# A change to a kernel

A Trainium2 kernel in Tile. Each change is traced through the code before it is run; then its result is given, and at the end why.

## The inputs

From the reference program:

~~~python
D_MODEL = 1024
BATCH = 1
SEQ = 512
DEPTH = 1
DEC_BATCH = 8
DEC_SEQ = 1
PAST_LEN = 1024
PAGE_SIZE = 128
HEAD_DIM = 64
R_HEADS = 8
R_WIDTH = R_HEADS * HEAD_DIM
DECAY_LORA = 64
ICLR_LORA = 64
GATE_LORA = 128
R_COLS = 3 * R_WIDTH + DECAY_LORA + ICLR_LORA + GATE_LORA
LNX_EPS = 64e-5
CONV_CH = 512
CONV_K = 31
SWA_GROUPS = ((128, 1), (512, 4), (2048, 16))
N_GROUPS = len(SWA_GROUPS)
G_HEADS = 4
A_WIDTH = N_GROUPS * G_HEADS * HEAD_DIM
Q_BLOCK = 128
ATTN_SCALE = HEAD_DIM ** -0.5
N_BRANCH = 3
D_FF = 2816
FFN_K = 3
OFF_R = 0
OFF_C = OFF_R + R_COLS
OFF_Q = OFF_C + 2 * CONV_CH
OFF_K = OFF_Q + A_WIDTH
OFF_V = OFF_K + A_WIDTH
OFF_GATE = OFF_V + A_WIDTH
IN_COLS = OFF_GATE + N_BRANCH * D_MODEL
ALPHA = (2 * DEPTH) ** 0.25
BETA = (8 * DEPTH) ** -0.25
LN_EPS = 1e-5
kernel_name = 'hybrid_rwkv7_conformer_dilated_swa_step'
~~~

The reference program's inputs, by name, type and shape:

~~~text
x_prompt: float32 [1, 512, 1024]
x_sample: float32 [8, 1, 1024]
state_shift: float32 [1, 8, 1, 1792]
state_wkv: float32 [1, 8, 8, 64, 64]
state_conv: float32 [1, 8, 30, 512]
cache_swa_a: float32 [1, 8, 128, 2, 4, 64]
cache_swa_b: float32 [1, 8, 512, 2, 4, 64]
cache_swa_c: float32 [1, 8, 1024, 2, 4, 64]
state_ffn: float32 [1, 8, 2, 5632]
w_in: float32 [1, 1024, 8192]
rwkv_mu: float32 [1, 1792]
rwkv_w0: float32 [1, 512]
rwkv_w_up: float32 [1, 64, 512]
rwkv_a0: float32 [1, 512]
rwkv_a_up: float32 [1, 64, 512]
rwkv_g_up: float32 [1, 128, 512]
rwkv_k_k: float32 [1, 512]
rwkv_k_a: float32 [1, 512]
rwkv_r_k: float32 [1, 8, 64]
rwkv_ln_g: float32 [1, 512]
rwkv_ln_b: float32 [1, 512]
w_rwkv_out: float32 [1, 512, 1024]
conv_dw: float32 [1, 31, 512]
conv_dw_b: float32 [1, 512]
conv_ln_g: float32 [1, 512]
conv_ln_b: float32 [1, 512]
w_conv_out: float32 [1, 512, 1024]
w_attn_out: float32 [1, 256, 1024]
gate_b: float32 [1, 3, 1024]
w_o: float32 [1, 1024, 1024]
ln1_g: float32 [1, 1024]
ln1_b: float32 [1, 1024]
w_ffn_in: float32 [1, 1024, 5632]
ffn_dw: float32 [1, 3, 5632]
ffn_dw_b: float32 [1, 5632]
w_ffn_out: float32 [1, 2816, 1024]
ln2_g: float32 [1, 1024]
ln2_b: float32 [1, 1024]
~~~

## The kernel

This version passes the check below. Parts that the changes do not touch are left out, as marked.

~~~python
import math
from collections import deque
from contextlib import ExitStack
import numpy as np
import concourse.bass as bass
import concourse.tile as tile
from concourse import mybir
F32 = mybir.dt.float32
F32R = mybir.dt.float32r
AF = mybir.ActivationFunctionType
ALU = mybir.AluOpType
AX = mybir.AxisListType
NT = 520
HB = 260
ALPHA = 2.0 ** 0.25
EXPC = math.exp(-0.5)
LN_EPS = 1e-5
GN_EPS = 64e-5
SCALE = 0.125
NEG = -1.0e30
R_ORDER = [12, 13, 4, 5, 6, 7, 0, 1, 2, 3, 8, 9, 10, 11]
G_ORDER = [1, 2, 0]
B_ORDER = [1, 2, 0]
N_EARLY = 0
N_R = 0
Z_ORDER = (R_ORDER[:N_R] + [c for j in range(4) for c in (18 + j, 14 + j)] + R_ORDER[N_R:]
# ... lines 27 to 31 left out
_PP = [('mu', 14), ('w0', 4), ('a0', 4), ('k_k', 4), ('k_a', 4), ('r_k', 4), ('gng', 4), ('gnb', 4),
# ... lines 33 to 38 left out
NPP = _o
# ... lines 40 to 43 left out
    def add(name, a):
        full = np.zeros((128, a.shape[1]), np.float32)
        full[:a.shape[0]] = a
        out.append((name, full))
# ... lines 48 to 77 left out
    def place(lst):
        off, o = {}, 0
        for n, a in lst:
            off[n] = (o, a.shape[1])
            o += a.shape[1]
        return off, np.concatenate([a for _, a in lst], 1).astype(np.float32)
    return place(plain) + place(out)
COFF, CST, ROFF, CSR = make_consts()
NCST, NCSR = CST.shape[1], CSR.shape[1]
IN_SHAPES = {
# ... lines 88 to 93 left out
OUT_SHAPES = {
# ... lines 95 to 100 left out
def build(tc, nc, I, O):
    V, S, T, G = nc.vector, nc.scalar, nc.tensor, nc.gpsimd
    st = ExitStack()
    HP = 1000000
    NZ, NF, NL, NA = 18, 24, 10, 5
    PD, PA, PG = 3, 2, 3
    LOW = 100000
    AHEAD = (0, 5, 8)
    YG = 7
    GT2 = ()
    LQ = nc.gpsimd
    YK, YI, YL, YA = 20, 50, 8, 4
    def hp(more=0):
        return tc.high_priority(HP + more)
    cp = st.enter_context(tc.tile_pool(name="cp", bufs=1))
    wp = st.enter_context(tc.tile_pool(name="wp", bufs=2))
    pool = st.enter_context(tc.tile_pool(name="pool", bufs=NF))
    ph = ExitStack()
    sp = ph.enter_context(tc.tile_pool(name="sp", bufs=2))
    pd = st.enter_context(tc.tile_pool(name="pd", bufs=PD, space=bass.MemoryType.PSUM))
    pf = st.enter_context(tc.tile_pool(name="pf", bufs=3, space=bass.MemoryType.PSUM))
    dr = st.enter_context(tc.tile_pool(name="dr", bufs=2, space=bass.MemoryType.DRAM))
    def t2(name, shape=(128, NT), dt=F32):
        return pool.tile(list(shape), dt, tag="t2", name=name)
    def z2(name, shape=(128, NT), dt=F32):
        return pool.tile(list(shape), dt, tag="z", bufs=NZ, name=name)
    def l2(name, shape=(128, NT), dt=F32):
        return pool.tile(list(shape), dt, tag="l2", bufs=NL, name=name)
    def a2(name, shape=(128, NT), dt=F32):
        return pool.tile(list(shape), dt, tag="a2", bufs=NA, name=name)
    def fg(name):
        return pf.tile([128, 512], F32, tag="fg", bufs=PG, name=name)
    def fl(name):
        return pf.tile([128, 512], F32, tag="fl", bufs=PA, name=name)
    def act(out, in_, func=AF.Copy, **kw):
        return S.activation(out, in_, func, **kw)
    def tt(out, a, b, op):
        return V.tensor_tensor(out, a, b, op=op)
    def stt(out, a, s, b, op0=ALU.mult, op1=ALU.add):
        return V.scalar_tensor_tensor(out, a, s, b, op0=op0, op1=op1)
    def ts(out, a, s1, s2, op0=ALU.mult, op1=ALU.add):
        return V.tensor_scalar(out, a, s1, s2, op0=op0, op1=op1)
    otz, xiz = t2, t2
    H1, J1, H2, J2 = (1,), range(2,8), (0,1), (7,)
    W = ''
# ... lines 146 to 152 left out
    nE1, gate2, nS, NH, NG = 7, 8, 3, 6, 3
    HS = (slice(0, HB), slice(HB, NT))
    def hact(out, ps, *a, **kw):
        for h in range(2):
            act(out[:, HS[h]], ps[h], *a, **kw)
    def htt(out, ps, b):
        for h in range(2):
            tt(out[:, HS[h]], ps[h], b[:, HS[h]], ALU.mult)
    def hstt(x, a, ps):
        for h in range(2):
            stt(x[:, HS[h]], x[:, HS[h]], a, ps[h])
    x_hi = cp.tile([128, 8, NT], F32R, tag="xh", name="x_hi")
    x_lo = cp.tile([128, 8, NT], F32R, tag="xl", name="x_lo")
    pp = cp.tile([128, NPP], F32, name="pp")
    cst = cp.tile([128, NCST], F32, name="cst")
    csr = cp.tile([128, NCSR], F32R, name="csr")
    def cache_pieces():
        for nm, rows, skip, cut in (('a', 127, 1, 127), ('b', 511, 1, 73), ('c', 1024, 0, 64)):
            for b in range(8):
                for r in range(0, rows, cut):
                    yield (O['o_c' + nm][b:b + 1, r * 512:(r + cut) * 512],
                           I['c' + nm][b:b + 1, (skip + r) * 512:(skip + r + cut) * 512])
    pieces = cache_pieces()
    def cache_step(n=1):
        for _ in range(n):
            pc = next(pieces, None)
            if pc is not None:
                nc.sync.dma_start(*pc)
    nload, last_split, quiet = [0], [None], [False]
    def split(hi, lo, src):
        act(hi, src)
        return tt(lo, src, hi.bitcast(F32), ALU.subtract)
    def split1(alloc, name, src):
        hi = alloc(f"{name}h", dt=F32R)
        lo = alloc(f"{name}l", dt=F32R)
        split(hi, lo, src)
        return hi, lo
    def parts(key, alloc, name, src):
        return (src,) if key in W else split1(alloc, name, src)
    def wload(src, n):
        raw = wp.tile([128, 8, 128], F32, tag="raw", bufs=2, name="raw")
        with tc.issue_after(x_load.ins):
            ins = nc.sync.dma_start(raw[:, :n].rearrange("p k m -> p (k m)"), src)
        nload[0] += 1
        if nload[0] > 1 and late:
            with tc.issue_after(ins.ins):
                late.popleft()()
        elif nload[0] > 6:
            with tc.issue_after(ins.ins):
                cache_step(0 if quiet[0] else 3 if nload[0] % 4 == 0 else 1)
        return raw
    def wsplit(raw, n, where=None):
        if where is None:
            where = [[wp.tile([128, 8, 128], F32R, tag=t, name=t) for t in ("whi", "wlo")]]
        ks, k0 = [], 0
        for hi, lo in where:
            m = min(hi.shape[1], n - k0)
            if m > 0:
                last_split[0] = split(hi[:, :m], lo[:, :m], raw[:, k0:k0 + m])
                ks += [(hi[:, k], lo[:, k]) for k in range(m)]
            k0 += m
        return ks
    def wunit(src, n, where=None):
        with hp():
            return wsplit(wload(src, n), n, where)
    def wz(*allocs):
        return [[alloc("wz", (128, 4, 128), F32R) for _ in range(2)] for alloc in allocs]
    late = deque()
    w0 = []
    with hp():
        whi0, wlo0 = [wp.tile([128, 8, 128], F32R, tag=t, name=t) for t in ("whi", "wlo")]
        raw0 = wp.tile([128, 8, 128], F32, tag="raw", bufs=2, name="raw")
# ... lines 225 to 234 left out
    def P(name, i=0, n=1):
        o = PPO[name] + i
        return pp[:, o:o + n]
    def C(name, rows=128):
        o, n = COFF[name]
        return cst[:rows, o:o + n]
    def R(name, rows=128):
        o, n = ROFF[name]
        return csr[:rows, o:o + n]
    ident = C('ident')
    XS = [(x_hi[:, k, :], x_lo[:, k, :]) for k in range(8)]
    sshift = sp.tile([128, 14, 8], F32, name="sshift", bufs=1)
    omu = sp.tile([128, 14], F32, name="omu", bufs=1)
    gbh = sp.tile([128, 24], F32, name="gbh", bufs=1)
    oma = sp.tile([128, 4], F32, name="oma", bufs=1)
    def load_pp():
        nc.sync.dma_start(pp, I['pp'])
        ts(omu, P('mu', 0, 14), -1.0, 1.0)
        V.tensor_scalar(gbh, P('gb', 0, 24), 0.5, None, op0=ALU.mult)
        ts(oma, P('k_a', 0, 4), -1.0, 1.0)
    def load_csr(o, n):
        raw = t2(f"csr{o}")[:, :n]
        nc.sync.dma_start(raw, I['csr'][:, o:o + n])
        act(csr[:, o:o + n], raw)
    lor = []
    def lora_load(l):
        raw = t2(f"lr{l}", (128, 4, 128))
        nc.sync.dma_start(raw.rearrange("p k m -> p (k m)"), I['lora'][l])
        lor.append(parts("l", lambda n, dt: t2(n, (128, 4, 128), dt), f"lw{l}", raw))
    def load_first():
        load_pp()
        nc.sync.dma_start(sshift, I['sshift'])
        if N_R:
            for l in range(3):
                lora_load(l)
# ... lines 270 to 275 left out
    epsb = cp.tile([128, 2], F32, name="epsb")
    V.memset(epsb[:, 0:1], LN_EPS)
    V.memset(epsb[:, 1:2], GN_EPS)
    last_mm, last_one, nmm, stages = [None], [None], [0], deque()
    def mm3(ps, w, X, first, last, halves):
        for i, h in enumerate(halves):
            for k, ((hi, lo), (xh, xl)) in enumerate(zip(w, X)):
# ... lines 283 to 292 left out
    def dps(n=2):
        return [pd.tile([128, 512], F32, tag="d", name="ps")[:, :HB] for h in range(n)]
    def densemm(ps, w, X, first=True, last=True, halves=(0, 1)):
        with tc.high_priority(-LOW):
            mm3(ps, w, X, first, last, halves)
    def dense(w, X):
        ps = dps()
        densemm(ps, w, X)
        return ps
    zi = [0]
    def zchunk():
        i = zi[0]
        zi[0] += 1
        w = w0 if i == 0 else wunit(I['wz'][i], 8)
        return dense(w, XS)
    def mmh(name, lhsT, X, psl=None, start=True, stop=True, rows=128):
        r = []
        if len(X) == 1:
            lhsT = lhsT.bitcast(F32)
        for h in range(2):
            p_ = fg(f"{name}{h}") if psl is None else psl[h]
            for i, x in enumerate(X):
                T.matmul(p_[:rows, :HB], lhsT=lhsT, rhs=x[:, HS[h]], start=start and i == 0,
                         stop=stop and i == len(X) - 1)
            r.append(p_)
        return r
    CY = []
    ZM, CU, qkv, mg, ks = {}, [], {}, [], []
    XR, XC, XA, XM = [], [], [], []
    OT = []
    inv = []
    last_m = [None]
    shp = sp.tile([128, 14, 9], F32, name="shp", bufs=1)
    smp = sp.tile([128, 6, 4, 8], F32, name="smp", bufs=1)
    pct = sp.tile([128, 4, 8], F32, name="pct", bufs=1)
    def rchunk(c):
        psv = zchunk()
        ze = z2(f"ze{c}")
        zm = z2(f"zm{c}")
        with hp():
            hact(ze, psv)
            hact(zm, psv, AF.Identity, scale=omu[:, c:c + 1])
        stt(zm[:, 1:512], ze[:, 0:511], P('mu', c), zm[:, 1:512])
        stt(zm[:, 512:520], sshift[:, c, :], P('mu', c), zm[:, 512:520])
        G.tensor_copy(shp[:, c, :], ze[:, 511:520])
        return zm
    def lora(l, p, X, out, *a, **kw):
        for h in range(2):
            ps = fg("lor")[:, :HB]
            wx = ((0, 0), (0, 1), (1, 0))[:2 * len(X) - 1]
            for i, (w, x) in enumerate(wx):
                T.matmul(ps, lhsT=lor[l][w][:, p, :], rhs=X[x][:, HS[h]], start=i == 0, stop=i == len(wx) - 1)
            act(out[:, HS[h]], ps, *a, **kw)
    gs, bdv = [], []
    gt2 = l2
    sqkv = sp.tile([128, 18, 8], F32, name="sqkv", bufs=1)
    stat = [sp.tile([128, 2, 4, 2, 4], F32, name=f"stat{f}", bufs=1) for f in range(2)]
    OF = [[], []]
    def tok(x, i, fam):
        return x[:, i * 128:(i + 1) * 128] if fam == 0 else x[:, i:512:4]
    def res(x, i):
        return x[:, i * 130:i * 130 + 128]
    def hact_res(out, ps):
        for h in range(2):
            act(out.rearrange("p (i n) -> p i n", i=4)[:, :, h * 65:h * 65 + 65],
                ps[h].rearrange("p (n i) -> p i n", i=4))
    def queue(mms):
        prev = None
        for mm in mms:
            with ExitStack() as es:
                if prev is not None:
                    es.enter_context(tc.issue_after(prev.ins))
                prev = mm()
        return prev
    def scores(fam, i):
        ps = [fl("s").rearrange("p (a b) -> p a b", a=2) for a in range(2)]
        lo = 128 if (fam == 0 and i == 0) else 0
        def mm(a, pr, g):
            o = a * 64
            if fam == 0:
                return lambda: T.matmul(ps[a][:, pr, lo:256], lhsT=qkv[0][0][pr][o:o + 64, i * 128:(i + 1) * 128],
                                        rhs=qkv[0][1][pr][o:o + 64, (i - 1) * 128 + lo:(i + 1) * 128],
                                        start=True, stop=True)
            return lambda: T.matmul(ps[a][:, pr, g * 128:(g + 1) * 128], lhsT=res(qkv[1 + g][0][pr], i)[o:o + 64],
                                    rhs=res(qkv[1 + g][1][pr], i)[o:o + 64], start=True, stop=True)
# ... lines 378 to 392 left out
    def values(fam, i, s, VT):
        kbs = (1,) if (fam == 0 and i == 0) else (0, 1)
        PTs = []
        for pr in range(2):
            pt = fl("pt").rearrange("p (a b c) -> p a b c", a=2, b=2)
            PT = a2("PT", (128, 2, 2, 128))
# ... lines 399 to 413 left out
    def exchange(fam, t):
        a = [stat[0][:, fam, t].rearrange("p q h -> p (q h)"),
             stat[1][32 * t:32 * t + 32, fam].rearrange("p i q h -> p i (q h)")]
        G.dma_start(a[1 - fam], a[fam])
    def family(fam, VT):
        for i in range(4):
            s = scores(fam, i)
            yield YA
            values(fam, i, s, VT(i))
            if fam == 0:
                exchange(0, i)
            yield YA
    def spread(q):
        ex = sp.tile([128, 2, 32, 2], F32, tag="ex", name="ex")
        src = smp[:, q].rearrange("p a b -> p (a b)")
        tt(ex, src[:, None, :, None].to_broadcast([128, 2, 32, 2]),
           C('pm')[:, None, None, :].to_broadcast([128, 2, 32, 2]), ALU.mult)
        ps = fl("spr")
        T.matmul(ps[:, :64], lhsT=ex.rearrange("p a b c -> p (a b c)"), rhs=C('E'), start=True, stop=True)
        return ps
    def stream_rwkv():
# ... lines 435 to 452 left out
        for p in range(4):
            g = t2(f"g{p}")
            lora(2, p, gx, g)
            gd = dr.tile([128, NT], F32, tag=f"gd{p}", bufs=1, name=f"gd{p}")
# ... lines 457 to 489 left out
        def seg(x, sb):
            return x[:, sb * 256:sb * 256 + 256].rearrange("p (s j) -> p s j", j=64)
        dX = [[dr.tile([128, 4, 512], F32, tag=f"d{i}{sb}", bufs=1, name=f"d{i}{sb}") for i in range(4)]
              for sb in range(2)]
        vd = dr.tile([128, 4, NT], F32, tag="vd", bufs=1, name="vd")
        scr = dr.tile([2, 2, 2, 16, 1024], F32, tag="scr", bufs=1, name="scr")
        scx = dr.tile([2, 2, 16, 64, 64], F32, tag="scx", bufs=1, name="scx")
        sct = dr.tile([2, 2, 16, 1024], F32, tag="sct", bufs=1, name="sct")
# ... lines 498 to 504 left out
        NB = {}
# ... lines 506 to 572 left out
        bd = dr.tile([128, NT], F32, tag="bd", bufs=1, name="bd")
        G.dma_start(bd, bsv)
        bdv.extend((bd, vd))
        nd = sp.tile([128, 32, 32], F32, tag="nd", bufs=1, name="nd")
        G.dma_start(nd.rearrange("p i j -> p (i j)"), scr.rearrange("a b s c e -> (a b s c) e"))
        xd = sp.tile([128, 32, 32], F32, tag="xd", bufs=1, name="xd")
# ... lines 579 to 601 left out
        XI = {}
        for sb in range(2):
            T1 = t2("T1", (128, 16, 32))
            X = [xiz(f"X{sb}{i}", (128, 4, 2, 64)) for i in range(2)]
# ... lines 606 to 640 left out
        L = {}
        heads = [(p, par) for p in range(4) for par in range(2)]
        def stage(k, n, ins):
            if n >= C0 and k in SG:
                stages.append(ins)
        def reload(n):
            sb, c = n // 4, n % 4
            L[n] = [t2(f"rl{i}", (128, 4, 128)) for i in range(4)]
            for x, d in zip(L[n], dX[sb]):
                LQ.dma_start(x, d[:, :, c * 128:(c + 1) * 128])
            vc = sp.tile([128, 4, 64], F32, tag="vc", name="vc")
            LQ.dma_start(vc, vd[:, :, n * 64:n * 64 + 64])
            L[n].append(vc)
        for sb in range(2):
            for c in range(4):
                first = sb == 0 and c == 0
                n = sb * 4 + c
                A_ = lambda par, p: L[n][par][:, p]
                B_ = lambda p: L[n][2][:, p]
                K_ = lambda p, i: L[n][3][:, p, i * 64:i * 64 + 64]
                X_ = lambda p: XI[sb][p // 2][:, c, p % 2, :]
# ... lines 662 to 692 left out
                qs = sp.tile([128, 256], F32, tag="qs", name="qs")
# ... lines 694 to 715 left out
                Sn = sp.tile([128, 4, 64], F32, tag="S", name="S")
# ... lines 717 to 730 left out
    def stream_gn():
# ... lines 732 to 736 left out
        for h in range(2):
            sl = slice(h * 256, 256 + h * 264)
            n = 256 + h * 8
            if h:
                yield ('w', 'o1')
                yield ('w', 'samp')
            def hl(key, name, src, rows=128):
                if key in W:
                    return (src,)
                x = [gt2(f"{name}{i}", (rows, n), F32R) for i in range(2)]
                split(x[0], x[1], src)
                return x
            def mmx(ps, lhsT, x, start=True, stop=True):
                for i, v in enumerate(x):
                    T.matmul(ps, lhsT=lhsT.bitcast(v.dtype), rhs=v, start=start and i == 0,
                             stop=stop and i == len(x) - 1)
# ... lines 753 to 783 left out
    def stream_rsamp():
        yield ('w', 'b1')
        sv = sp.tile([128, 6, 64], F32, name="sv", bufs=1)
        for q in range(5):
            act(sv[:, q, :], spread(q)[:, :64])
        ps = spread(5)
        for vh in range(2):
            act(sv[vh * 64:vh * 64 + 64, 5, 0:32], ps[vh * 64:vh * 64 + 64, vh * 32:vh * 32 + 32])
        so = sp.tile([128, 32], F32, name="so", bufs=1)
        for q in range(4):
# ... lines 794 to 797 left out
            def kb(i):
                return sv[:, i:i + 1, :].to_broadcast([128, 8, 64])
            sa = sp.tile([128, 8], F32, tag="sa", name="sa")
# ... lines 801 to 811 left out
        ps = fl("sot")
# ... lines 813 to 821 left out
    def stream_conv():
        accs = []
        cps = sp.tile([128, 4, 8], F32, name="cps", bufs=1)
# ... lines 825 to 875 left out
    def stream_attn():
# ... lines 877 to 880 left out
        VB = {}
        def vb(i):
            if i not in VB:
                ps = fl("vt")
                for g in range(2):
                    for p in range(2):
                        T.transpose(ps[:, g * 256 + p * 128:g * 256 + p * 128 + 128],
                                    res(qkv[1 + g][2][p], i), ident)
                VB[i] = a2(f"vb{i}", (128, 2, 256))
                act(VB[i], ps.rearrange("p (a b) -> p a b", a=2))
            return lambda kb, hd: VB[i][:, kb, hd * 64:hd * 64 + 64]
# ... lines 892 to 896 left out
        VA = []
        kinds = qkv[0]
        for ih in range(2):
            ps = fl("vt")
            for i in range(2):
                for p in range(2):
                    T.transpose(ps[:, i * 256 + p * 128:i * 256 + p * 128 + 128],
                                tok(kinds[2][p], 2 * ih + i, 0), ident)
            va = a2(f"va{ih}", (128, 2, 256))
            act(va, ps.rearrange("p (a b) -> p a b", a=2))
            VA.append(va)
        yield from family(0, lambda i: lambda kb, hd: VA[(i - 1 + kb) // 2][:, (i - 1 + kb) % 2, hd * 64:hd * 64 + 64])
        for f in range(2):
            m, l = stat[f][:, :, :, 0], stat[f][:, :, :, 1]
            mx = sp.tile([128, 4, 4], F32, tag="mx", name="mx")
            e = sp.tile([128, 2, 4, 4], F32, tag="me", name="me")
            tt(mx, m[:, 0], m[:, 1], ALU.min)
            tt(e, mx[:, None].to_broadcast([128, 2, 4, 4]), m, ALU.subtract)
            act(e, e, AF.Exp)
            tt(l, l, e, ALU.mult)
# ... lines 917 to 919 left out
            for p in range(2):
                wt = a2("wt", (128, 4, 2, 64))
                V.tensor_copy(wt, mx[:, :, 2 * p:2 * p + 2, None].to_broadcast([128, 4, 2, 64]))
                ps = fl("xa")
                for i in range(4):
                    T.transpose(tok(ps, i, f), wt[:, i].rearrange("p a b -> p (a b)"), ident)
                tt(OF[f][p], OF[f][p], ps, ALU.mult)
        for p in range(2):
            tt(OF[0][p], OF[0][p], OF[1][p], ALU.add)
            XA.append((a2(f"xah{p}", dt=F32R), a2(f"xal{p}", dt=F32R)))
            split(*(x[:, 0:512] for x in XA[p]), OF[0][p])
        yield 15
        yield ('p', 'comb')
    def stream_asamp():
        yield ('w', 'q0')
        srq = sp.tile([128, 3, 64], F32, name="srq", bufs=1)
        srk = sp.tile([128, 6, 64], F32, name="srk", bufs=1)
        for q in range(9):
            ex = sp.tile([128, 4, 16, 2], F32, tag="ex", name="ex")
            src = sqkv[:, 2 * q:2 * q + 2].rearrange("p a b -> p (a b)")
            tt(ex, src[:, None, :, None].to_broadcast([128, 4, 16, 2]),
               C('pm')[:, None, None, :].to_broadcast([128, 4, 16, 2]), ALU.mult)
            ps = fl("spr")
            T.matmul(ps[:, :64], lhsT=ex.rearrange("p a b c -> p (a b c)"), rhs=C('E'), start=True, stop=True)
            act(srq[:, q, :] if q < 3 else srk[:, q - 3, :], ps[:, :64])
        scr_ = sp.tile([128, 83], F32, name="scr_", bufs=1)
        for i in range(10):
            yield 2
            kx = l2("kx", (128, 8, 64))
            G.dma_start(kx.rearrange("p a b -> p (a b)"), I['kx'][i])
            g = 0 if i < 4 else (1 if i < 8 else 2)
            tt(kx, kx, srq[:, g:g + 1, :].to_broadcast([128, 8, 64]), ALU.mult)
            V.tensor_reduce(scr_[:, i * 8:i * 8 + 8], kx, axis=AX.X, op=ALU.add)
        tmp3 = sp.tile([128, 3, 64], F32, name="tmp3", bufs=1)
# ... lines 954 to 956 left out
        sml = sp.tile([128, 4], F32, name="sml", bufs=1)
        V.tensor_reduce(sml[:, 0:1], scr_, axis=AX.X, op=ALU.max)
        ps = fl("smx")
        T.transpose(ps[0:1, :128], sml[:, 0:1], ident)
        mxr = sp.tile([1, 2, 128], F32, name="mxr", bufs=1)
        act(mxr[:, 0, :], ps[0:1, :128])
        V.tensor_reduce(mxr[:, 1, 0:32], mxr[:, 0, :].rearrange("p (q r) -> p r q", q=4), axis=AX.X, op=ALU.max)
        V.tensor_copy(mxr[:, 0, :].rearrange("p (q r) -> p q r", q=4), mxr[:, 1:2, 0:32].to_broadcast([1, 4, 32]))
        ps = fl("smb")
        T.matmul(ps[:, 0:1], lhsT=mxr[:, 0, :], rhs=C('one', 1), start=True, stop=True)
        V.tensor_scalar(sml[:, 1:2], ps[:, 0:1], -SCALE, None, op0=ALU.mult)
        act(scr_, scr_, AF.Exp, scale=SCALE, bias=sml[:, 1:2], accum_out=sml[:, 2:3])
        ps = fl("sml")
        T.matmul(ps[:, 0:1], lhsT=C('selsum'), rhs=sml[:, 2:3], start=True, stop=True)
        V.reciprocal(sml[:, 3:4], ps[:, 0:1])
        osum = sp.tile([128, 64], F32, name="osum", bufs=1)
        tt(tmp3, srk[:, 3:6, :], scr_[:, 80:83, None].to_broadcast([128, 3, 64]), ALU.mult)
        V.tensor_reduce(osum, tmp3.rearrange("p a b -> p b a"), axis=AX.X, op=ALU.add)
        for i in range(10):
            yield 2
            vx = l2("vx", (128, 8, 64))
            G.dma_start(vx.rearrange("p a b -> p (a b)"), I['vx'][i])
            tt(vx, vx, scr_[:, i * 8:i * 8 + 8, None].to_broadcast([128, 8, 64]), ALU.mult)
            os2 = sp.tile([128, 64], F32, tag="os2", name="os2")
            V.tensor_reduce(os2, vx.rearrange("p a b -> p b a"), axis=AX.X, op=ALU.add)
            tt(osum, osum, os2, ALU.add)
        V.tensor_scalar(osum, osum, sml[:, 3:4], None, op0=ALU.mult)
        ps = fl("sao")
        for a in range(2):
            T.matmul(ps[a * 64:a * 64 + 64, :16], lhsT=osum, rhs=C('selA')[:, a * 16:a * 16 + 16], start=True, stop=True)
        yield ('w', 'comb')
        for p in range(2):
            split(*(x[:, 512:520] for x in XA[p]), ps[:, p * 8:p * 8 + 8])
        yield ('p', 'XA')
    def stream_dense():
# ... lines 992 to 995 left out
        for j in range(4):
            psg = zchunk()
            sg = z2(f"sg{j}")
            with hp():
                hact(sg, psg, AF.Sigmoid)
            yield 6.5
            psu = zchunk()
            u = l2(f"u{j}")
            with hp():
                htt(u, psu, sg)
            CU.append(u)
            yield 6.5
            yield ('p', f'c{j}')
# ... lines 1009 to 1012 left out
        def group(g):
            kinds = []
            qkv[g] = kinds
            for t in range(3):
                prs = []
                kinds.append(prs)
                for p in range(2):
                    psv = zchunk()
                    x = z2(f"qkv{g}{t}{p}")
                    sq = sqkv[:, t * 6 + g * 2 + p, :]
                    if g == 0:
                        with hp():
                            hact(x, psv)
                        G.tensor_copy(sq, x[:, 512:520])
                        if t:
                            G.dma_start(O['o_ka'][t - 1, p], x[:, 384:512])
                    else:
                        with hp():
                            hact_res(x, psv)
                        xi = x.rearrange("p (i n) -> p i n", i=4)
                        G.tensor_copy(sq.rearrange("p (n i) -> p i n", i=4), xi[:, :, 128:130])
                        if t:
                            G.dma_start(O['o_kb'][g - 1, t - 1, p].rearrange("p (i n) -> p i n", i=4), xi[:, :, 0:128])
                    prs.append(x)
                    yield 5.4
            yield ('p', f'q{g}')
        def gate(br, j):
            psv = zchunk()
            gt = (a2 if br == B_ORDER[2] and 6 <= j < AHEAD[2] else z2)(f"gt{br}{j}")
            with hp():
                hact(gt, psv, AF.Tanh, scale=0.5, bias=gbh[:, br * 8 + j:br * 8 + j + 1])
            return gt
        outs = {2: ('wat', XA, 2, 'XA'), 1: ('wcv', XC, 4, 'XC'), 0: ('wrw', XR, 4, 'XR')}
        def branch(i, js, na):
# ... lines 1047 to 1049 left out
            for j in js[:na]:
                ahead.append(gate(br, j))
                yield 6.5
            yield ('w', ev)
            for j in js:
                gt = ahead[j] if j < len(ahead) else gate(br, j)
                w = wunit(I[wn][j], n)
                pb = dense(w, X)
                if i == 0:
                    mg.append(gt)
                if i == 2:
                    XM.append((t2(f"m{j}h", dt=F32R), t2(f"m{j}l", dt=F32R)))
                with hp():
                    for h in range(2):
                        stt(gt[:, HS[h]], gt[:, HS[h]], 1.0, pb[h], ALU.add, ALU.mult)
                for sl in HS if i == 2 and j == 7 else (slice(0, NT),):
                    if i:
                        tt(mg[j][:, sl], mg[j][:, sl], gt[:, sl], ALU.add)
                    if i == 2:
                        hi, lo = [x[:, sl] for x in XM[j]]
                        act(hi, mg[j][:, sl], scale=0.5)
                        last_m[0] = stt(lo, mg[j][:, sl], 0.5, hi.bitcast(F32), ALU.mult, ALU.subtract)
                yield 6.5 + 0.8 * n
        yield from group(G_ORDER[0])
# ... lines 1074 to 1079 left out
    def run(streams):
        streams, off = zip(*streams)
        clock = [0.0] * len(streams)
        waits = [None] * len(streams)
        posted = {}
        live = set(range(len(streams)))
        while live:
            ok = [i for i in live if waits[i] is None or waits[i] in posted]
            i = min(ok, key=lambda n: (max(clock[n], posted.get(waits[n], 0.0)), n))
            if waits[i] is not None:
                clock[i] = max(clock[i], posted[waits[i]])
                waits[i] = None
            with ExitStack() as es:
                es.enter_context(tc.high_priority(-off[i][0]))
                if inv and off[i][1]:
                    es.enter_context(tc.issue_after(inv[0].ins))
                r = next(streams[i], None)
            if r is None:
                live.discard(i)
            elif isinstance(r, tuple):
                if r[0] == 'w':
                    waits[i] = r[1]
                else:
                    posted[r[1]] = clock[i]
            else:
                clock[i] += r
    run([(stream_rwkv(), (0, 0)), (stream_gn(), (0, 0)), (stream_attn(), (0, 0)), (stream_asamp(), (10000, 1)), (stream_conv(), (20000, 1)),
         (stream_rsamp(), (0, 1)), (stream_dense(), (0, 0))])
    ph.close()
    rp = st.enter_context(tc.tile_pool(name="rp", bufs=1))
    def proj_ln(units, X, nF, nA, nE, gate, nG, wq, wm, res, lg, lb, out, l2):
        def ones(ps, x, first, last):
            for i, v in enumerate(x):
                ins = T.matmul(ps[:, :HB], lhsT=R('ones'), rhs=v, start=first and i == 0, stop=last and i == 1)
            return ins
        def add(ps, src, whole, first, last, name):
            if whole:
                return T.matmul(ps[:, :HB], lhsT=R('ones').bitcast(F32), rhs=src, start=first, stop=last)
            d = [l2(f"{name}{i}", (128, HB), F32R) for i in range(2)]
            last_dve[0] = split(d[0], d[1], src)
            return ones(ps, d, first, last)
        sums = {}
        def into(key, src, own):
            if key not in sums:
                sums[key] = [src, own]
                return
            x, mine = sums[key]
            if not mine:
                sums[key] = [l2("ls", (128, HB)), True]
            G.tensor_tensor(sums[key][0], x, src, op=ALU.add)
        us = {}
        def product(j, halves):
            if j not in us:
                us[j] = units(j)
            ps = dps(len(halves))
            for i, (w, k0) in enumerate(us[j]):
                with ExitStack() as es:
                    if behind:
                        skip[0] -= 1
                        if skip[0] < 0:
                            es.enter_context(tc.issue_after(behind.pop().ins))
                    densemm(ps, w, X[k0:k0 + len(w)], i == 0, i == len(us[j]) - 1, halves)
            return ps
        behind, skip = [], [nG]
        cn, s1, s2 = {}, {}, {}
        def head(h, js, sa, ps):
            for j in js:
                y = res[j][:, HS[h]]
                if ps is None:
                    p_ = product(j, (h,))[0]
                else:
                    p_ = ps[h]
                with hp(4000 - 1000 * h):
                    stt(y, y, ALPHA, p_)
                with hp(3000 - 1000 * h):
                    into(("a", h), y, False)
                    if j == nA - 1:
                        add(sa, sums["a", h][0], (h, j) in wm, True, True, "lr")
        def shift(h, sa):
            with hp(3000 - 1000 * h):
                cn[h] = l2("cn", (128, HB))
                act(cn[h], sa[:, :HB], AF.Copy, scale=-1.0 / (128 * nA))
                s1[h], s2[h] = fl(f"ld{h}"), fg(f"lv{h}")
                for j in range(nE, 8):
                    y = res[j][:, HS[h]]
                    stt(y, y, ALPHA, cn[h])
        def shift_first(h):
            with ExitStack() as es:
                es.enter_context(hp(2000 - 1000 * h))
                if h and nA > 1:
                    es.enter_context(tc.issue_after(last_split[0].ins))
                for j in range(nA):
                    y = res[j][:, HS[h]]
                    tt(y, y, cn[h], ALU.add)
                    sq = l2("lsq", (128, HB))
                    act(sq, y, AF.Square)
                    into(("q", h), sq, True)
        def tail(h):
            for j in range(nA, 8):
                p_ = product(j, (h,))[0]
                y = res[j][:, HS[h]]
                with hp(4000 - 1000 * h):
                    if j < nE:
                        stt(y, y, ALPHA, p_)
                        last_dve[0] = tt(y, y, cn[h], ALU.add)
                    else:
                        last_dve[0] = tt(y, y, p_, ALU.add)
                with hp(3500 - 1000 * h):
                    sq = l2("lsq", (128, HB))
                    act(sq, y, AF.Square)
                    if j < 7:
                        into(("q", h), sq, True)
                        into(("y", h), y, False)
                    if j == 6:
                        add(s2[h], sums["q", h][0], (h, j) in wq, True, False, "lq")
                        add(s1[h], sums["y", h][0], (h, j) in wm, True, False, "lr")
                    if j == 7:
                        add(s1[h], y, (h, j) in wm, False, True, "lr")
                        last_one[0] = add(s2[h], sq, (h, j) in wq, False, True, "lq")
        rs, rc = {}, {}
        def rstd(h):
            with hp(6000 - 1000 * h):
                m2 = l2("lm2", (128, HB))
                rs[h] = rsd = l2("lrs", (128, HB))
                act(m2, s1[h][:, :HB], AF.Square, scale=1.0 / 1024)
                stt(rsd, s2[h][:, :HB], 1.0 / 1024, m2, ALU.mult, ALU.subtract)
                act(rsd, rsd, AF.Sqrt, bias=epsb[:, 0:1])
                rc[h] = V.reciprocal(rsd, rsd)
                for j in range(nS):
                    y = res[j][:, HS[h]]
                    stt(y, s1[h][:, :HB], -1.0 / 1024, y)
        def finish(h, js, after=None):
            with hp(6000 - 1000 * h):
                for j in js:
                    y = res[j][:, HS[h]]
                    if j >= nS:
                        with tc.issue_after(rc[h].ins):
                            stt(y, s1[h][:, :HB], -1.0 / 1024, y)
                    with ExitStack() as es:
                        if after is not None:
                            es.enter_context(tc.issue_after(after.ins))
                        rc[h] = stt(y, y, P(lg, j), rs[h], ALU.mult, ALU.mult)
                    act(y, y, AF.Identity, bias=P(lb, j))
                    out(j, h, y)
        last_dve = [None]
        if nF:
            sa = [fl(f"lm{h}") for h in range(2)]
            for j in range(nF):
                ps = product(j, (0, 1))
                for h in range(2):
                    head(h, (j,), sa[h], ps)
            for h in range(2):
                shift(h, sa[h])
            shift_first(0)
            tail(0)
            shift_first(1)
            behind.append(last_one[0])
            rstd(0)
            finish(0, range(gate))
            tail(1)
            finish(0, range(gate, 8), last_dve[0])
            rstd(1)
            finish(1, range(8))
        else:
            for h in range(2):
                sa = fl(f"lm{h}")
                head(h, range(nA), sa, None)
                shift(h, sa)
                shift_first(h)
                tail(h)
                rstd(h)
                finish(h, range(8))
    rr = []
    for j in range(8):
        rr.append(rp.tile([128, NT], F32, name=f"r{j}"))
        if j in (0, 1, 7):
            G.dma_start(rr[j], I['xT'][:, j, :])
    h_hi = cp.tile([128, 8, NT], F32R, tag="xh", name="h_hi")
    h_lo = cp.tile([128, 8, NT], F32R, tag="xl", name="h_lo")
    XH = [(h_hi[:, j, :], h_lo[:, j, :]) for j in range(8)]
    def ln1_out(j, h, y):
        split(h_hi[:, j, HS[h]], h_lo[:, j, HS[h]], y)
    def wo_unit(j):
        q = j - nF1
        where = wz(z2, z2) if 2 <= q < 6 else wz(t2, t2) if q == 6 else wz(a2, a2) if q == 7 else None
        quiet[0] = True
        with ExitStack() as es:
            if j:
                es.enter_context(tc.issue_after(last_m[0].ins))
            r = [(wunit(I['wo'][j], 8, where), 0)]
        quiet[0] = False
        if j in range(1, 6):
            nc.sync.dma_start(rr[j + 1], I['xT'][:, j + 1, :])
        return r
    proj_ln(wo_unit, XM, nF1, nF1 or 4, nE1, 8, nG1, wq1, wm1, rr, 'l1g', 'l1b', ln1_out, l2)
    sff = rp.tile([128, 44, 8, 2], F32, name="sff")
    nc.sync.dma_start(sff, I['sffn'])
    sfs = rp.tile([128, 44, 8], F32, name="sfs")
    nu = rp.tile([128, 44, 10], F32, name="nu")
    fw = P('fdw', 0, 132).rearrange("p (c k) -> p c k", k=3)
    stmp = t2("stmp", (128, 44, 8))
    G.tensor_tensor(stmp, sff[:, :, :, 0], fw[:, :, 0:1].to_broadcast([128, 44, 8]), op=ALU.mult)
    G.tensor_tensor(sfs, sff[:, :, :, 1], fw[:, :, 1:2].to_broadcast([128, 44, 8]), op=ALU.mult)
    G.tensor_tensor(sfs, sfs, stmp, op=ALU.add)
    G.dma_start(O['o_ffs'], sff)
    XF = []
    ft = [t2] * NF + [a2] * NA + [l2] * NL + [z2] * (44 - NF - NL - NA)
    FT = [(ft[i], ft[43 - i]) for i in range(22)]
    def ffn_taps(c, u, y):
        G.tensor_copy(nu[:, c, :], u[:, 510:520])
        tt(y[:, 512:520], y[:, 512:520], sfs[:, c, :], ALU.add)
        stt(y[:, 1:512], u[:, 0:511], P('fdw', c * 3 + 1), y[:, 1:512])
        stt(y[:, 2:512], u[:, 0:510], P('fdw', c * 3 + 0), y[:, 2:512])
    def ffn_evac(c, u, y, ps, halves):
        with hp():
            for h, p_ in zip(halves, ps):
                act(u[:, HS[h]], p_)
            for h, p_ in zip(halves, ps):
                act(y[:, HS[h]], p_, AF.Identity, scale=P('fdw', c * 3 + 2), bias=P('fdb', c))
    early = []
    for i in range(NH):
        early.append((wunit(I['wfi'][i], 8, (wz(t2, a2) if i > 3 else wz(z2, z2)) if i >= 2 else None), z2("fu"), z2("fy")))
    for h in range(2):
        for i in range(NH):
            w, u, y = early[i]
            ps = dps(1)
            with ExitStack() as es:
                if h == 0 and i >= NG:
                    es.enter_context(tc.issue_after(last_one[0].ins))
                densemm(ps, w, XH, halves=(h,))
            ffn_evac(i // 2 + 22 * (i % 2), u, y, ps, (h,))
    def ffn_chunk(c, i):
        if i < NH:
            _, u, y = early[i]
        else:
            u, y = z2("fu"), z2("fy")
            ffn_evac(c, u, y, dense(wunit(I['wfi'][i], 8), XH), (0, 1))
        ffn_taps(c, u, y)
        return y
    for i in range(22):
        yg = ffn_chunk(i, 2 * i)
        act(yg, yg, AF.Silu)
        yu = ffn_chunk(22 + i, 2 * i + 1)
        tt(yg, yg, yu, ALU.mult)
        hi, lo = [t(f"f{i}", dt=F32R) for t in FT[i]]
        split(hi, lo, yg)
        XF.append((hi, lo))
    nc.sync.dma_start(O['o_ffn'], nu)
    wb = [cp.tile([128, 4, 8, 128], F32R, tag=t, name=f"w{t}") for t in ("xh", "xl")]
    def fo_units(j):
        r = []
        for i, (k0, n) in enumerate(((0, 8), (8, 8), (16, 6))):
            q = 3 * j + i - 20
            r.append((wunit(I['wfo'][j][:, k0 * 128:(k0 + n) * 128], n,
                            [[wb[0][:, q], wb[1][:, q]]] if q >= 0 else None), k0))
        return r
    def ln2_out(j, h, y):
        nc.sync.dma_start(O['yT'][j][:, HS[h]], y)
    proj_ln(fo_units, XF, 6, 6, 6, gate2, nG2, wq2, wm2, rr, 'l2g', 'l2b', ln2_out, z2)
    st.close()
def pack(inp):
    f = {k: np.asarray(v) for k, v in inp.items()}
    c_ = np.ascontiguousarray
    d = {}
    x = np.concatenate([f['x_prompt'][0], f['x_sample'][:, 0]], 0)
    d['xT'] = c_(x.T.reshape(8, 128, NT).transpose(1, 0, 2))
    def wt(w):
        k, n = w.shape[0] // 128, w.shape[1] // 128
        return w.reshape(k, 128, n, 128).transpose(2, 1, 0, 3)
    d['wz'] = c_(wt(f['w_in'][0])[Z_ORDER].reshape(64, 128, 1024))
    d['wo'] = c_(wt(f['w_o'][0]).reshape(8, 128, 1024))
    order = [c for i in range(22) for c in (i, 22 + i)]
    d['wfi'] = c_(wt(f['w_ffn_in'][0])[order].reshape(44, 128, 1024))
    d['wfo'] = c_(wt(f['w_ffn_out'][0]).reshape(8, 128, 2816))
    d['wat'] = c_(wt(f['w_attn_out'][0]).reshape(8, 128, 256))
    d['wcv'] = c_(wt(f['w_conv_out'][0]).reshape(8, 128, 512))
    d['wrw'] = c_(wt(f['w_rwkv_out'][0]).reshape(8, 128, 512))
    z64 = np.zeros((64, 512), np.float32)
    d['lora'] = c_(np.stack([np.concatenate([f['rwkv_w_up'][0], z64], 0),
                             np.concatenate([z64, f['rwkv_a_up'][0]], 0), f['rwkv_g_up'][0]]))
    def col(v):
        return v.reshape(-1, 128).T
    cols = {
        'mu': col(f['rwkv_mu'][0]), 'w0': col(f['rwkv_w0'][0]), 'a0': col(f['rwkv_a0'][0]),
        'k_k': col(f['rwkv_k_k'][0]), 'k_a': col(f['rwkv_k_a'][0]), 'r_k': col(f['rwkv_r_k'][0].reshape(512)),
        'gng': col(f['rwkv_ln_g'][0]), 'gnb': col(f['rwkv_ln_b'][0]),
        'cdw': f['conv_dw'][0].T.reshape(4, 128, 31).transpose(1, 0, 2).reshape(128, 124),
        'cdb': col(f['conv_dw_b'][0]), 'clg': col(f['conv_ln_g'][0]), 'clb': col(f['conv_ln_b'][0]),
        'gb': col(f['gate_b'][0].reshape(3072)), 'l1g': col(f['ln1_g'][0]), 'l1b': col(f['ln1_b'][0]),
        'fdw': f['ffn_dw'][0].T.reshape(44, 128, 3).transpose(1, 0, 2).reshape(128, 132),
        'fdb': col(f['ffn_dw_b'][0]), 'l2g': col(f['ln2_g'][0]), 'l2b': col(f['ln2_b'][0]),
    }
    d['pp'] = c_(np.concatenate([cols[n] for n, _ in _PP], 1))
    d['cst'] = CST
# ... lines 1374 to 1380 left out
    for nm, t in (('kx', 0), ('vx', 1)):
        parts = []
        for a in kv:
            n = a.shape[1] // 4
            y = a[:, :, t].reshape(8, 4, n, 2, 2, 64)
            parts.append(y.transpose(1, 3, 0, 4, 2, 5).reshape(128, n, 64))
        y = np.concatenate(parts, 1)
        d[nm] = c_(y.reshape(128, 10, 512).transpose(1, 0, 2))
# ... lines 1389 to 1391 left out
def unpack(o):
    y = o['yT'].reshape(1024, NT).T
    y_p, y_s = y[None, :512], y[512:, None]
    sh = o['o_shift'].transpose(2, 1, 0).reshape(9, 1792)
    sh_p, sh_s = sh[None, 0:1][None], sh[1:, None][None]
    wp = o['o_wkvp'].reshape(2, 64, 4, 64).transpose(2, 0, 3, 1).reshape(1, 1, 8, 64, 64)
    ws = o['o_wkvs'].reshape(4, 2, 4, 8, 2, 8, 64).transpose(3, 2, 4, 1, 0, 5, 6).reshape(1, 8, 8, 64, 64)
    cp_ = o['o_convp'].transpose(2, 0, 1).reshape(1, 1, 30, 512)
    cs = o['o_convs'].reshape(4, 128, 8, 31)[..., 1:].transpose(2, 3, 0, 1).reshape(1, 8, 30, 512)
    new = o['o_new'].reshape(2, 64, 3, 3, 2, 8)[:, :, 1:].transpose(3, 5, 2, 4, 0, 1).reshape(3, 8, 1, 2, 4, 64)
    def heads(a):
        n = a.shape[-1]
        return a.reshape(2, 2, 2, 64, n).transpose(4, 0, 1, 2, 3).reshape(1, 1, n, 2, 4, 64)
    ap = heads(o['o_ka'])
    kb = o['o_kb'].reshape(2, 2, 2, 128, 4, 128).swapaxes(4, 5).reshape(2, 2, 2, 128, 512)
    bp, cpr = heads(kb[0]), heads(kb[1])
    sam = [np.concatenate([o['o_c' + n].reshape(8, r, 2, 4, 64), new[i]], 1)[None]
           for i, (n, r) in enumerate((('a', 127), ('b', 511), ('c', 1024)))]
    nu = o['o_ffn'].transpose(2, 1, 0).reshape(10, 5632)
    fp = nu[None, None, 0:2]
    s1 = o['o_ffs'][..., 1].transpose(2, 1, 0).reshape(8, 1, 5632)
    fs = np.concatenate([s1, nu[2:, None]], 1)[None]
    res = (y_p, y_s, sh_p, sh_s, wp, ws, cp_, cs, ap, sam[0], bp, sam[1], cpr, sam[2], fp, fs)
    return tuple(np.ascontiguousarray(a) for a in res)
def kernel(**inputs):
    import concourse.bacc as _bacc
    from concourse.bass_utils import run_bass_kernel_spmd as _run
    packed = pack(inputs)
    nc = _bacc.Bacc("TRN2", target_bir_lowering=False, num_devices=1)
    arrays, ins, outs = {}, {}, {}
    for name, shape in IN_SHAPES.items():
        a = packed[name]
        assert a.shape == shape, (name, a.shape, shape)
        arrays[f"in_{name}_dram"] = a
        ins[name] = nc.dram_tensor(f"in_{name}_dram", shape, F32, kind="ExternalInput").ap()
    for i, (name, shape) in enumerate(OUT_SHAPES.items()):
        outs[name] = nc.dram_tensor(f"out_{i}_dram", shape, F32, kind="ExternalOutput").ap()
    with tile.TileContext(nc, schedule_with_timeline_sim=True) as tc:
        build(tc, nc, ins, outs)
    r = _run(nc, [arrays], core_ids=[0])
    return unpack({name: r.results[0][f"out_{i}_dram"] for i, name in enumerate(OUT_SHAPES)})
~~~

## The check

Each version is built for the chip and then run in the instruction-level simulator with its race detector on. The run must end, and the outputs must be finite and agree with the reference within bounds. A version can fail by a data race, a semaphore race, a deadlock, NaN or inf, wrong values, a read of memory that it has not written, or a refusal by the build. The simulator fills memory that was never written with NaN and refuses most reads of bytes that still belong to an earlier tile. Tile gives a tile its slot at its first write; tiles of one tag take their slots in the order in which the code first writes them, while other ready work may be reordered; a deadlock over slots is found when the kernel is built.

## Change 1, to the kernel above

~~~diff
--- before.py
+++ after.py
@@ -1249,9 +1249,11 @@
                 tail(h)
                 rstd(h)
                 finish(h, range(8))
+    def r2(name, shape=(128, NT), dt=F32):
+        return rp.tile(list(shape), dt, tag="r", bufs=8, name=name)
     rr = []
     for j in range(8):
-        rr.append(rp.tile([128, NT], F32, name=f"r{j}"))
+        rr.append(r2(f"r{j}"))
         if j in (0, 1, 7):
             G.dma_start(rr[j], I['xT'][:, j, :])
     h_hi = cp.tile([128, 8, NT], F32R, tag="xh", name="h_hi")
@@ -1282,9 +1284,7 @@
     G.tensor_tensor(sfs, sff[:, :, :, 1], fw[:, :, 1:2].to_broadcast([128, 44, 8]), op=ALU.mult)
     G.tensor_tensor(sfs, sfs, stmp, op=ALU.add)
     G.dma_start(O['o_ffs'], sff)
-    XF = []
-    ft = [t2] * NF + [a2] * NA + [l2] * NL + [z2] * (44 - NF - NL - NA)
-    FT = [(ft[i], ft[43 - i]) for i in range(22)]
+    XF = [None] * 22
     def ffn_taps(c, u, y):
         G.tensor_copy(nu[:, c, :], u[:, 510:520])
         tt(y[:, 512:520], y[:, 512:520], sfs[:, c, :], ALU.add)
@@ -1308,23 +1308,156 @@
                     es.enter_context(tc.issue_after(last_one[0].ins))
                 densemm(ps, w, XH, halves=(h,))
             ffn_evac(i // 2 + 22 * (i % 2), u, y, ps, (h,))
-    def ffn_chunk(c, i):
-        if i < NH:
-            _, u, y = early[i]
-        else:
-            u, y = z2("fu"), z2("fy")
-            ffn_evac(c, u, y, dense(wunit(I['wfi'][i], 8), XH), (0, 1))
-        ffn_taps(c, u, y)
-        return y
-    for i in range(22):
-        yg = ffn_chunk(i, 2 * i)
-        act(yg, yg, AF.Silu)
-        yu = ffn_chunk(22 + i, 2 * i + 1)
-        tt(yg, yg, yu, ALU.mult)
-        hi, lo = [t(f"f{i}", dt=F32R) for t in FT[i]]
-        split(hi, lo, yg)
-        XF.append((hi, lo))
+    hd = dr.tile([128, 8, NT], F32, tag="hd", bufs=1, name="hd")
+    for j in range(8):
+        G.dma_start(hd[:, j], rr[j])
+    TT = [l2] * 10 + [a2] * 5 + [z2]
+    def blocks(k0, h):
+        return [(h_hi[:, k, HS[h]], h_lo[:, k, HS[h]]) for k in range(k0, k0 + 4)]
+    RB = {1: blocks(0, 0), 2: blocks(4, 0), 3: blocks(4, 1)}
+    def sums_of_input():
+        n = 0
+        raw = {}
+        for q in (5, 6, 7, 4):
+            RB[q] = []
+            for k0 in (0, 2):
+                t = raw[q, k0] = t2(f"tr{q}", (128, 2, HB))
+                for i in range(2):
+                    k, d = k0 + i, t[:, i]
+                    b11, b12, b21, b22 = rr[k][:, HS[0]], rr[k][:, HS[1]], rr[k + 4][:, HS[0]], rr[k + 4][:, HS[1]]
+                    if q == 5:
+                        tt(d, b11, b12, ALU.subtract)
+                    elif q == 6:
+                        stt(d, raw[5, k0][:, i], -1.0, b22, ALU.mult, ALU.subtract)
+                    elif q == 7:
+                        tt(d, b22, b12, ALU.subtract)
+                    else:
+                        stt(d, raw[6, k0][:, i], -1.0, b21, ALU.mult, ALU.subtract)
+                hi, lo = [TT[n + i](f"T{q}", (128, 2, HB), F32R) for i in range(2)]
+                n += 2
+                split(hi, lo, t)
+                RB[q] += [(hi[:, i], lo[:, i]) for i in range(2)]
+    def block_product(ps, w, X, first, last):
+        with tc.high_priority(-LOW):
+            for k, ((hi, lo), (xh, xl)) in enumerate(zip(w, X)):
+                for q, (a, x) in enumerate(((hi, xh), (hi, xl), (lo, xh))):
+                    with tc.issue_after(last_mm[0].ins):
+                        last_mm[0] = T.matmul(ps, lhsT=a, rhs=x, start=first and k == 0 and q == 0,
+                                              stop=last and k == 3 and q == 2, skip_group_check=not first)
+    def gated(i, ya, yb):
+        act(ya, ya, AF.Silu)
+        raw = ya if i < 2 else t2(f"f{i}")
+        tt(raw, ya, yb, ALU.mult)
+        XF[i] = raw
+        if i < 2:
+            split_f(i, t2)
+    def split_f(i, *alloc):
+        hi, lo = [t(f"f{i}", dt=F32R) for t in alloc * (2 // len(alloc))]
+        split(hi, lo, XF[i])
+        XF[i] = (hi, lo)
+    def classic(i):
+        ys = []
+        for e in range(2):
+            c, n = i + 22 * e, 2 * i + e
+            if n < NH:
+                _, u, y = early[n]
+            else:
+                u, y = z2("fu"), z2("fy")
+                ffn_evac(c, u, y, dense(wunit(I['wfi'][n], 8), XH), (0, 1))
+                if e == 0:
+                    yield
+            ffn_taps(c, u, y)
+            ys.append(y)
+        gated(i, *ys)
+    def seven(i, odd):
+        bank = fl if odd else fg
+        A, C_, B = [p[:, :HB] for p in (bank("sA"), bank("sC"), fg("sB"))]
+        ua, ub = z2("fu"), z2("fu")
+        with hp():
+            raw = [[r2("wr", (128, 4, 128)) for _ in range(2)] for e in range(2)]
+            for e, q in ((0, 0), (1, 0), (1, 1), (0, 1)):
+                ins = nc.sync.dma_start(raw[e][q].rearrange("p k m -> p (k m)"),
+                                        I['wfi'][2 * i + e][:, q * 512:q * 512 + 512])
+            with tc.issue_after(ins.ins):
+                cache_step(2)
+            first = [wp.tile([128, 8, 128], F32R, tag=t, name=t) for t in ("whi", "wlo")]
+            sm = r2("ws", (128, 4, 128))
+        def weights(src, where=None, alloc=z2):
+            with hp():
+                hi, lo = where or [t("wz", (128, 4, 128), F32R) for t in (z2, alloc)]
+                last_split[0] = split(hi, lo, src)
+                return [(hi[:, k], lo[:, k]) for k in range(4)]
+        def added(out, a, b):
+            with hp():
+                tt(out, a, b, ALU.add)
+            return out
+        def copy(out, ps, **kw):
+            with hp():
+                act(out, ps, **kw)
+        block_product(A, weights(raw[0][0], [x[:, 0:4] for x in first]), RB[1], True, True)
+        copy(ua[:, HS[0]], A)
+        block_product(C_, weights(added(sm, raw[1][0], raw[1][1]), [x[:, 4:8] for x in first]), RB[5], True, True)
+        yield
+        block_product(A, weights(added(sm, sm, raw[0][0])), RB[6], False, True)
+        copy(ua[:, HS[1]], A)
+        block_product(B, weights(raw[0][1]), RB[2], True, True)
+        with hp():
+            tt(ua[:, HS[0]], ua[:, HS[0]], B, ALU.add)
+        yield
+        block_product(A, weights(added(raw[1][0], raw[1][0], raw[0][0])), RB[7], False, True)
+        copy(ub[:, HS[1]], A, scale=-1.0)
+        with hp():
+            stt(ub[:, HS[1]], C_, -1.0, ub[:, HS[1]])
+        w4 = weights(raw[1][1], alloc=r2)
+        w3 = weights(added(sm, sm, raw[0][1]), alloc=r2)
+        yield
+        block_product(A, w4, RB[4], False, True)
+        copy(ub[:, HS[0]], A, scale=-1.0)
+        block_product(C_, w3, RB[3], False, True)
+        with hp():
+            tt(ua[:, HS[1]], ua[:, HS[1]], C_, ALU.add)
+        ys = []
+        for c, u in ((22 + i, ub), (i, ua)):
+            y = z2("fy")
+            with hp():
+                act(y, u, AF.Identity, scale=P('fdw', c * 3 + 2), bias=P('fdb', c))
+            ffn_taps(c, u, y)
+            ys.append(y)
+        gated(i, ys[1], ys[0])
+    for i in range(NH // 2):
+        for _ in classic(i):
+            pass
+    sums_of_input()
+    odd, i, left = 0, NH // 2, None
+    while i < 22:
+        one = two = None
+        if 'CSCSCSCSCSCSCSCSCSC'[i - 3] == 'S':
+            one, odd, i = seven(i, odd), 1 - odd, i + 1
+        if i < 22 and 'CSCSCSCSCSCSCSCSCSC'[i - 3] == 'C':
+            two, i = classic(i), i + 1
+        if one:
+            next(one)
+        if left:
+            next(left, None)
+            left = None
+        if two:
+            next(two)
+        if one:
+            next(one)
+        if two:
+            next(two, None)
+        if one:
+            next(one)
+            left = one
+    if left:
+        next(left, None)
     nc.sync.dma_start(O['o_ffn'], nu)
+    for i in range(2, 22):
+        n = 2 * (i - 2)
+        split_f(i, *[l2 if q < 10 else a2 if q < 15 else z2 if q < 20 else t2 for q in (n, n + 1)])
+    rr = [(r2 if j < 5 else z2)(f"h{j}") for j in range(8)]
+    for j in range(8):
+        G.dma_start(rr[j], hd[:, j])
     wb = [cp.tile([128, 4, 8, 128], F32R, tag=t, name=f"w{t}") for t in ("xh", "xl")]
     def fo_units(j):
         r = []
~~~

### Trace

1. The hunks, in order:
   - `r2` is added. `rr` moves from eight separate `rp` tiles to tag "r", bufs=8, still [128, 520] F32.
   - `ft`/`FT` are removed and `XF = [None] * 22`. The old list placed the 44 split halves on t2, a2, l2 and z.
   - The old `ffn_chunk` loop is replaced. New parts: DRAM tile `hd`, `TT`, `RB`, `sums_of_input` (t2, l2, a2, z), `block_product`, `gated`, `split_f`, `classic`, and `seven` (tags z, r, whi, wlo; banks fg, fl), with a driver loop over a string of C and S.
   - After the loop come splits for i = 2..21, then a reload of eight `rr` tiles (five "r", three "z") from `hd`.

2. Does the "r" rename lose anything? Before, there were eight tiles of 2080 bytes; now there are eight slots of the same size. `rr[j]` is written by the `G.dma_start` or `nc.sync.dma_start` loads as before. `ln1_out` splits the final `y`, so `rr` then holds the layer-norm output, which `hd[:, j]` saves. `sums_of_input` reads `rr` and is traced before any `r2("wr")`. The slots free after those reads.

3. Is the algebra right? Let a = raw[0][0], b = raw[0][1], c = raw[1][0], d = raw[1][1], with input blocks x11, x12 (k 0-3) and x21, x22 (k 4-7).
   - RB5 = x11-x12, RB6 = x12-x11-x22, RB7 = x22-x12, RB4 = x11-x12+x22-x21.
   - A takes a·x11 and is copied to `ua[:, HS[0]]`. B = b·x21 is added there, giving a·x11+b·x21, as wanted.
   - A then adds (a+c+d)·RB6, giving U, copied to `ua[:, HS[1]]`. C_ = (c+d)·RB5, later plus (a+b+c+d)·x22. The x22 coefficient of the sum is -(a+c+d)+(a+b+c+d) = b, and the x12 coefficient is (a+c+d)-(c+d) = a. The x11 terms cancel.
   - A adds (a+c)·RB7. -A-C_ has x22 coefficient (a+c+d)-(a+c) = d, x12 coefficient -(a+c+d)+(a+c)+(c+d) = c+d-d = c, and x11 coefficient -a+(a+c+d)-(c+d) = 0. Right.
   - A adds d·RB4. -A has x21 coefficient d, and x11 coefficient -a+(a+c+d)-d = c. Right.
   - c is overwritten by `added(raw[1][0], raw[1][0], raw[0][0])` only after `sm` took c+d. The algebra closes.

4. Do the PSUM groups survive the reads in the middle? A starts once with `start=first and k == 0 and q == 0`, and later products pass first=False. The Trainium skill's PSUM page allows a synchronised read of a partial sum, and neither ScalarE nor VectorE changes the written bits. A, C_ and B are separate [128, 512] tiles, hence separate banks, so no other `start` clears them.

5. Do the banks suffice? The first unit, i=4, has odd=0: A, C_ and B on fg (3 slots). Unit 6 has odd=1: A and C_ on fl (2 slots). Its B on fg is first written after `next(left)` ends unit 4. Unit 8 takes fg again, while unit 6 still holds both fl slots. B of 6 was released by its add, so fg fits. The classic units use tag "d".

6. The driver: i=3 gives 'C', so `next(two)` then `next(two, None)`. i=4 gives S with C=5: `seven` gets three `next` calls and becomes `left`. A middle trip, i=12, pairs with 13 and finishes 10 through `left`. The last is i=20 with 21, index 18 of a 19-character string. `seven` has three yields, so the fourth `next` with a default finishes it. No index runs out.

7. The "r" slots during `seven`: four wr, one ws, then the low halves of `w4` and `w3`, 7 in all. When unit 6 loads its four and writes sm, unit 4 holds only the two low halves: 2+4+1 = 7 of 8. Both `first` tiles are written at 0:4 and 4:8 with no yield between, so whi and wlo (2 slots each) do not cross.

8. `TT` has 10+5+1 = 16 entries, and `n` reaches 4·2·2 = 16. l2 holds 10, a2 holds 5, z holds 1 until the last `seven` ends. After that all are free for the splits.

9. t2 slots up to the end of the loop. `pool` has bufs=NF=24, and `t2` passes no other count. `gated` for i=0 and 1 calls `split_f(i, t2)`; `alloc * (2 // len(alloc))` gives (t2, t2), so 4 slots stay. For i ≥ 2, `raw = ... t2(f"f{i}")` takes one slot each, 20 in all for 2..21. The eight `tr` tiles are read only inside `sums_of_input` and go back. At the end of the loop 4+20 = 24 slots are held. This exactly fits.

10. Does the final split fit in those 24? The line is `split_f(i, *[l2 if q < 10 else a2 if q < 15 else z2 if q < 20 else t2 for q in (n, n + 1)])` with n = 2(i-2).
   - i=2..6: q 0..9, l2. Each trip releases one t2 raw.
   - i=7, 8: a2. i=9: q=14 on a2 and q=15 on z. i=10, 11: q 16..19, z. After i=11 ten raws are gone, so t2 holds 4+10 = 14.
   - i=12: q=20, 21, both t2. 14+2 = 16 at the peak, 15 after the raw goes.
   - i=16: 18 held before, peak 20, 19 after.
   - i=20: 22 held before, peak 24, 23 after.
   - i=21: q=38, 39. Held before: 4 + 18 halves of 12..20 + raw 21 = 23. Peak 25.

11. Can the 25th be avoided? `split` does `act(hi, src)` then `tt(lo, src, hi.bitcast(F32), ALU.subtract)`. `hi` takes slot 24. `lo` is a separate tile whose first write is the same instruction that last reads `src`, so raw 21 cannot be released before `lo` has a slot. The other 23 are: XF[0] and XF[1] halves (4), halves of 12..20 (18), and the new `hi` of 21. All are read by `product` in the later `proj_ln(fo_units, XF, ...)`, for every j up to 7 and each half.

12. Could those products finish first? `fo_units` covers k0=16 with 6 blocks, so XF[21] itself is in each unit's third part. Output j=0 therefore needs `lo` of 21. Units j=1..7 still read XF[0], XF[1] and 12..20 afterwards, and the matmuls are written j by j, with the banks of "d" awaiting completed groups. Nothing can release a t2 slot, so `lo` waits for its own instruction. The cycle does not depend on timing.

13. Is some t2 tile freed that was counted? `stmp`, `XM` and the early `wz(t2, a2)` weights are not counted. The `rr` reload uses r2 for five and z2 for three, outside t2. The old layout had exactly 24 t2 halves, with sources on z (`yg`), so it never needed a 25th; the new one keeps the source in t2.

14. Remaining: z after the reload holds 5 halves plus 3 `h` tiles, leaving 10 for the `proj_ln` temporaries. The `hd` loads follow the `hd` stores through Tile's tracking. No finding there.

15. Weighing: algebra, banks and "r" slots close. The slot shortage at i=21 is certain on every schedule and is met when the build assigns slots, before any value is computed. The forecast is a deadlock over tag "t2", found when the kernel is built.

Verdict before the run: it deadlocks (chance of passing: 4 in 100).

### Result

The version deadlocked.

~~~text
DeadlockException: Deadlock detected!
Tile whi_12048 (needed by I-12050, InstActivation from kernel.py::136) is waiting for a slot of tag 'whi' (without tag= or offset=, a tile's tag is its name) of pool 'wp' (bufs=2); all of that tag's slots are held by whi_11898, whi_12041.
Tile f21_11856 (needed by I-11858, InstTensorTensor from kernel.py::138) is waiting for a slot of tag 't2' of pool 'pool' (bufs=24); all of that tag's slots are held by f0_8945, f0_8946, f12_11819, f12_11820, f13_11823, f13_11824, f14_11827, f14_11828, f15_11831, f15_11832, f16_11835, f16_11836, f17_11839, f17_11840, f18_11843, f18_11844, f19_11847, f19_11848, f1_8959, f1_8960, f20_11851, f20_11852, f21_11707, f21_11855.
Tile raw_12201 (needed by I-12202, InstDMACopy from kernel.py::195) is waiting for a slot of tag 'raw' (without tag= or offset=, a tile's tag is its name) of pool 'wp' (bufs=2); all of that tag's slots are held by raw_12045, raw_12052.
If the tiles on a line above must be live at the same time, raise bufs= for their tag or give some of them another tag.
  line 1562, in kernel: with tile.TileContext(nc, schedule_with_timeline_sim=True) as tc:
~~~

## Trying a fix

Steps 10 and 11 found it. The message's second line is that 25th tile: `f21_11856` is the low half, `f21_11707` the unsplit source and `f21_11855` the high half, beside 22 kept halves in the 24 slots of `t2`. The `whi` and `raw` lines likely follow from it.

~~~diff
--- before.py
+++ after.py
@@ -1347,5 +1347,5 @@
     def gated(i, ya, yb):
         act(ya, ya, AF.Silu)
-        raw = ya if i < 2 else t2(f"f{i}")
+        raw = ya if i < 2 or i == 21 else t2(f"f{i}")
         tt(raw, ya, yb, ALU.mult)
         XF[i] = raw
~~~

Source 21 now stays in its `fy` tile on z, so t2 holds 23 at the loop's end. Before the last split it holds 22 halves, then exactly 24. On z, one source beside five halves makes six of 18, and once it has gone the five halves and the three `h` tiles leave ten for `proj_ln`. The finish of unit 20 still has room on z. What remains is the exact fit, and value bounds or a slot order that the deadlock hid. Chance of passing: 83 in 100.

The patched version passed the check.

The run confirms the patch for the check, though it was not run on a chip. It cures the shortage: source 21 stays in its `fy` tile until its split, and the arithmetic keeps its operands and order. What it gives up is one z slot held until then; `t2` still fills exactly, so one more `t2` tile live at the last split would bring the fault back. The pass does not show how much room z has left.

## Why change 1 failed

The deciding rule is the check's own: Tile gives a tile its slot at its first write, and a slot returns only after the last use of the tile that holds it. Where one instruction is both that last use and that first write, source and destination need separate slots. Before the change the sources of these splits lay in `fy` tiles on z, so `t2` had to hold only the kept halves.

On a chip. The build stops while the instructions are being ordered, so no program exists and nothing reaches a chip.

The trace in hindsight. Steps 9 to 11 decided the case and hold, and step 12 explained why no later product could free a half. The patched version keeps only source 21 elsewhere and passed, which supports in the simulator what steps 3 to 8 concluded on algebra, partial-sum reads, banks, driver and "r" slots. The trace did not foresee the `whi` and `raw` lines. It named no second fault, and the run showed none.

To carry over. When a change parks unsplit tiles in a tag and later splits them into the same tag, count each trip with source, high half and low half all live, since the source is released only after the low half has been written. Where each trip keeps two halves and frees one source, the last trip is the fullest.
